# A change to a kernel

A Trainium2 kernel in raw Bass. Each change is traced through the code before it is run; then its result is given, and at the end why.

## The inputs

From the reference program:

~~~python
D_MODEL = 1024
BATCH = 1
SEQ = 512
DEPTH = 2
CHUNK = 64
N_META = 16
Q_BLOCK = 128
EPS = 1e-5
N_A_LAYERS = DEPTH // 2
N_B_LAYERS = DEPTH - N_A_LAYERS
DIFF_HEAD_DIM = 64
DIFF_HEADS = D_MODEL // (2 * DIFF_HEAD_DIM)
DIFF_V_DIM = 2 * DIFF_HEAD_DIM
ROPE_THETA = 500000.0
ROT_DIM = DIFF_HEAD_DIM // 4
MLA_HEADS = D_MODEL // 64
MLA_NOPE = 64
MLA_ROPE = 32
MLA_V = 64
Q_LORA = 3 * D_MODEL // 8
KV_LORA = D_MODEL // 4
MLA_ROPE_THETA = 10000.0
D_FF = 128 * ((8 * D_MODEL // 3 + 127) // 128)
CONV_W = 3
DEPTH_2 = 1
CONV_WIDTH = D_MODEL
CONV_K = 3
HEAD_DIM = 64
N_Q_HEADS = 8
N_KV_HEADS = 2
GQA_GROUP = N_Q_HEADS // N_KV_HEADS
WINDOW = 128
BLOCK = WINDOW
ROPE_THETA_2 = 10000.0
Q_WIDTH = N_Q_HEADS * HEAD_DIM
KV_WIDTH = N_KV_HEADS * HEAD_DIM
D_FF_2 = 2816
FFN_CONV_K = 3
IN_SIZES = (CONV_WIDTH, CONV_WIDTH, CONV_WIDTH, Q_WIDTH, KV_WIDTH, KV_WIDTH, D_MODEL, D_MODEL)
IN_WIDTH = sum(IN_SIZES)
IN_SPLITS = tuple(int(c) for c in np.cumsum(IN_SIZES)[:-1])
def setup_inputs(seed=0):
    out = dict(first_inputs(seed))
    for name, value in second_inputs(seed + 1).items():
        if name != "x":
            out[name + "_2"] = value
    return out
def setup_inputs(seed=0):
    import zlib
    import numpy as np
    out = dict(_drawn_inputs(seed))
    spreads = {}
    factors = {'kv_norm': 8.0,
     'kv_a_norm': 8.0,
     'b_attn_norm': 8.0,
     'b_q_a_norm': 8.0,
     'ffn_conv_b': 7.058,
     'norm_mix_w_2': 2.924,
     'b_attn_out_2': 44.136,
     'sinks_2': 43.346,
     'norm_ffn_w_2': 13.546,
     'ffn_conv_b_2': 18.775,
     'norm_final_w_2': 8.3,
     'b_in_2': 3.637}
    for name, (base, spread) in spreads.items():
        noise = np.random.default_rng([zlib.crc32(name.encode()), seed]).standard_normal(out[name].shape)
        drawn = base * np.exp(spread * noise) if base else spread * noise
        out[name] = __import__('jax').numpy.asarray(drawn.astype(out[name].dtype))
    for name, factor in factors.items():
        out[name] = (out[name] * factor).astype(out[name].dtype)
    return out
~~~

## The kernel

This version passes the check below. Parts that the changes do not touch are left out, as marked.

~~~python
from contextlib import ExitStack
import numpy as np
import concourse.bass as bass
from concourse import mybir
F32 = mybir.dt.float32
F32R = mybir.dt.float32r
I32 = mybir.dt.int32
ALU = mybir.AluOpType
ACT = mybir.ActivationFunctionType
AX = mybir.AxisListType
P = 128
D = 1024
KD = D // P
META = 16
SEQ = 512
T1 = META + SEQ
T2 = SEQ
T3 = SEQ + 4
CH = T1 // 2
HEADS_A = 8
HEADS_B = 16
PAIRS = HEADS_B // 2
NOPE, ROPE = 64, 32
QB = 96
KKV = 2
KQ = 3
# ... lines 27 to 35 left out
J_A = 0
J_WO = J_A + 4 * HEADS_A
# ... lines 38 to 50 left out
TL_WO = 0
# ... lines 52 to 69 left out
N_A, N_SUB, N_F0, N_DD, N_KV, N_KQ, N_BO, N_FIN1, N_MIX, N_F2, N_FIN2 = 0, 1, 9, 10, 11, 12, 13, 14, 15, 16, 17
ACC = {N_F0: 1, N_DD: 10, N_KV: 19, N_KQ: 20, N_BO: 22, N_FIN1: 31, N_MIX: 40, N_F2: 49, N_FIN2: 58}
SQ = {N_A: 0, N_SUB: 8, N_F0: 16, N_DD: 24, N_KV: 32, N_KQ: 34, N_BO: 37, N_FIN1: 45, N_MIX: 53, N_F2: 61, N_FIN2: 69}
X_A, X_F0, X_KV, X_CKV, X_CQ, X_F1, X_C, X_AO, X_F2 = 0, 8, 16, 24, 26, 29, 37, 45, 49
G_WO, G_F0, G_DQ, G_BO, G_F1, G_CO, G_MX, G_F2 = 0, 8, 30, 38, 46, 68, 76, 84
# ... lines 75 to 131 left out
def wait(eng, semaphore, value):
    if not isinstance(value, int) or value > 0:
        eng.wait_ge(semaphore, value)
def program(nc, x_t, stream, params, positions, out):
    tabs_dram = nc.inline_tensor(rotary_tables(), "rotary_tables").ap()
    consts_dram = nc.inline_tensor(shape_constants(), "shape_constants").ap()
    with ExitStack() as ctx:
        def sb(name, shape, dt=F32):
            return ctx.enter_context(nc.sbuf_tensor(name, shape, dt))
        def sem(name):
            return ctx.enter_context(nc.semaphore(name))
# ... lines 143 to 148 left out
        g_hi = sb("g_hi", [P, KD, T1], F32R)
        g_lo = sb("g_lo", [P, KD, T1], F32R)
        par = sb("par", [P, NPAR])
        cst = sb("cst", [P, 3 * P + 2])
        ones = sb("ones", [P, P])
        small = sb("small", [P, 128])
        acc = sb("acc", [P, T1])
        r = sb("r", [P, T1])
        sq = sb("sq", [P, 2, T1])
# ... lines 158 to 170 left out
        o_buf = carve(KD * T1).rearrange("p (k t) -> p k t", k=KD)
# ... lines 172 to 174 left out
        cos_r = carve(T1)
        sin_r = carve(T1)
# ... lines 177 to 237 left out
        sums = small[:, 8:16]
# ... lines 239 to 242 left out
        sub_gain = small[:, 32:33]
        eps = small[:, 33:34]
# ... lines 245 to 257 left out
        ps = ctx.enter_context(nc.psum_tensor("ps", [P, 8, 512], F32))
# ... lines 259 to 270 left out
        chunk_taken = sem("chunk_taken")
# ... lines 272 to 291 left out
        sq_ready = sem("sq_ready")
        acc_step = sem("acc_step")
        ss_ready = sem("ss_ready")
        ln_done = sem("ln_done")
        r_ready = sem("r_ready")
        xh_done = sem("xh_done")
        x_ready = sem("x_ready")
        gh_done = sem("gh_done")
        g_ready = sem("g_ready")
# ... lines 301 to 306 left out
        qk_ready = sem("qk_ready")
# ... lines 308 to 312 left out
        exp_done = sem("exp_done")
# ... lines 314 to 318 left out
        o_taken = sem("o_taken")
        sub_step = sem("sub_step")
# ... lines 321 to 385 left out
        def output_b(h, idx):
            rows = slice(64 * (idx % 2), 64 * (idx % 2) + 64)
            nq = unit(idx)[1]
            bank = (2, 2, 3, 3, 3)[idx] if h + 1 < HEADS_B else (4, 4, 7, 7, 7)[idx]
# ... lines 390 to 398 left out
        def piece_end(piece):
            if closes_half(piece):
                return half_done, J_P + half_of(piece) + 1
            n = PIECES.index(piece)
# ... lines 403 to 407 left out
        def _(sp):
# ... lines 409 to 417 left out
            with sp.Fori(0, HALVES // 4 - 1) as i:
# ... lines 419 to 429 left out
        def _(pool):
            def lo_part(j, i=0):
                pool.wait_ge(hi_ready, j + 1 + 4 * i)
                wait(pool, half_done, j - 3 + 4 * i)
                for c in range(0, HW, HW // LO_CUTS):
                    cols = slice(c, c + HW // LO_CUTS)
                    last = nc.gpsimd.tensor_tensor(w_lo[:, j % 4, cols], w_raw[:, j % 4, cols],
                                                   w_hi[:, j % 4, cols].bitcast(F32), ALU.subtract)
# ... lines 438 to 443 left out
            with pool.Fori(0, HALVES // 4 - 1) as i:
# ... lines 445 to 450 left out
            for m, c in ((0, 0), (0, 256), (1, 0)):
                hm = h[:, m, META + c:META + c + 256]
                nc.gpsimd.tensor_tensor(hm, hm, acc[:, c:c + 256], ALU.mult).then_inc(fin_pool, 1)
        @block.tensor
        def _(pe):
            def passes(out_ap, j, b, xh, xl, k, cols, first, last):
                s, c = j % 4, slice(b * P, (b + 1) * P)
                nc.tensor.matmul(out_ap, w_hi[:, s, c], xh[:, k, cols], start=first, stop=False)
                nc.tensor.matmul(out_ap, w_hi[:, s, c], xl[:, k, cols], start=False, stop=False)
                return nc.tensor.matmul(out_ap, w_lo[:, s, c], xh[:, k, cols], start=False, stop=last)
            def tile(j, tl, blocks, xh, xl, T, ready, i=0):
                pe.wait_ge(lo_ready, j + 1 + 4 * i)
                wait(pe, tile_taken, tl - 1 + 4 * i)
                for bank, t0, n in chunks(T):
                    for b in range(blocks):
                        if ready and not bank:
                            pe.wait_ge(ready[0], ready[1] + b + 1)
# ... lines 468 to 480 stand in the diff
            def tile_pair(j, tl, blocks, xh, xl, T, ready, begun=False):
                if not begun:
                    for m in range(2):
                        for n in range(len(chunks(T))):
                            pair_blocks(j, tl, m, n, blocks, xh, xl, T, ready)
                pe.wait_ge(ready[0], ready[1] + blocks)
                for m in range(2):
                    for bank, t0, n in chunks(T):
                        last = passes(ps[:, 2 * ((j + m) % 2) + bank, 0:n], j + m, blocks - 1, xh, xl, blocks - 1,
                                      slice(t0, t0 + n), False, True)
                    last.then_inc(half_done, 1)
            def tiles(j, tl, n, blocks, xh, xl, T, ready, after_first=None, paired=False, begun=False):
                done = 0
                if paired:
                    tile_pair(j, tl, blocks, xh, xl, T, ready, begun)
                    done = 2
                if after_first:
                    tile(j, tl, blocks, xh, xl, T, ready)
                    after_first()
                    done = 1
                turns = (n - done) // 4
                if turns > 1 and tl > 1:
                    with pe.Fori(0, turns) as i:
                        for m in range(4):
                            tile(j + done + m, tl + done + m, blocks, xh, xl, T, ready, i)
# ... lines 506 to 515 stand in the diff
                for n, g in enumerate(GROUPS):
                    tiles(j, tl, 2 * g, KD, x_hi, x_lo, T, (x_ready, x0),
                          None if n else lambda: norm_sum(ACC[norm] + 9, T))
                    j, tl = j + 2 * g, tl + 2 * g
                    tiles(j, tl, KD, g, g_hi, g_lo, T, (g_ready, g0), paired=True)
                    j, tl, g0 = j + KD, tl + KD, g0 + g
            def first_sum(k):
                pe.wait_ge(sq_ready, k + 1)
                for bank, t0, n in chunks(T1):
                    last = nc.tensor.matmul(ps[:, 6 + bank, 0:n], ones[:, :], o_buf[:, k, t0:t0 + n],
                                            start=k == 0, stop=k == KD - 1)
                if k == KD - 1:
                    last.then_inc(ss_ready, 1)
            def piece_a(hd, p):
                m, c = divmod(p, 2)
                wait(pe, chunk_taken, 6 * hd + p - 1)
                for k in range(KD):
                    b = KD * m + k
                    if not c and (k == 0 or b % 6 == 0):
                        pe.wait_ge(lo_ready, J_A + 4 * hd + b // 6 + 1)
                    if isinstance(hd, int) and hd == 0 and p == 0:
                        pe.wait_ge(x_ready, X_A + k + 1)
                    last = passes(ps[:, c, 0:CH], J_A + b // 6, b % 6, x_hi, x_lo, k,
                                  slice(c * CH, c * CH + CH), k == 0, k == KD - 1)
                    if isinstance(hd, int) and hd == 0 and p == 0 and k < KD - 3:
                        first_sum(k + 3)
                    if c and (b % 6 == 5):
                        last.then_inc(half_done, 1)
                if p < 5:
                    last.then_inc(chunk_done, 1)
            def scores(hd, turn, idx):
                t, nq, q0 = unit(idx)
                if idx == 0:
                    pe.wait_ge(qk_ready, 2 * hd + 2)
                wait(pe, exp_done, 5 * hd + idx)
# ... lines 551 to 559 left out
            def transposes(hd, turn, idx):
# ... lines 561 to 565 left out
                if idx == 0:
                    pe.wait_ge(v_ready, hd + 1)
                    wait(pe, o_taken, u)
# ... lines 569 to 571 left out
                bank, c = (6, t * P) if t < 4 else (7, 0)
                last = nc.tensor.transpose(ps[:, bank, c:c + P], pb[:, 0:P], ident)
                last.then_inc(t_done, 1)
            def values(hd, turn, idx):
                t, nq, _ = unit(idx)
                u = 5 * hd + idx
                up, par_ = (turn + idx) % 2, turn % 2
                pe.wait_ge(pt_ready, u + 1)
                wait(pe, o_taken, u)
                o = ps[:, 7, P:P + nq]
                for b in range(t):
                    nc.tensor.matmul(o, v_tok[:, par_, b * P:b * P + P], pt[:, up, b * P:b * P + nq],
                                     start=b == 0, stop=False)
                nc.tensor.matmul(o, v_meta[:, par_, 0:P], pt_meta[:, up, 0:nq],
                                 start=t == 0, stop=True).then_inc(pv_done, 1)
            def value_transposes(hd, par_):
                pe.wait_ge(chunk_taken, 6 * hd + 6)
                wait(pe, pt_ready, 5 * hd)
                wait(pe, o_taken, 5 * hd)
# ... lines 591 to 593 left out
            def value_group(n):
                b, c = divmod(n, 2)
                t0, nt = (META + P * b, P) if b < 4 else (0, META)
                cols = slice(512 * c, 512 * c + 512)
                wait(pe, v_group_taken, n - 1)
                for k in range(KKV):
                    s, o = (J_B + k) % 4, ps[0:nt, 4 + n % 2, :]
                    nc.tensor.matmul(o, x_hi[:, k, t0:t0 + nt], w_hi[:, s, cols], start=k == 0, stop=False)
                    nc.tensor.matmul(o, x_lo[:, k, t0:t0 + nt], w_hi[:, s, cols], start=False, stop=False)
# ... lines 603 to 607 left out
            def piece_b(piece):
                kind, j = piece[0], J_P + half_of(piece)
                wait(pe, piece_taken, PIECES.index(piece))
                pe.wait_ge(lo_ready, j + 1)
                pe.wait_ge(x_ready, X_CKV + (KKV if kind == "k" else KKV + KQ))
                n, b0, k0 = {"k": (KKV, 0, 0), "q": (KQ, KKV, KKV), "r": (KQ, KKV + KQ, KKV)}[kind]
# ... lines 614 to 617 left out
                last.then_inc(piece_end(piece)[0], 1)
# ... lines 619 to 656 left out
            def head_b(h):
                more = h + 1 < HEADS_B
                def output_blocks(m, n):
                    pair_blocks(J_BO, TL_BO, m, n, KD, g_hi, g_lo, T3, (g_ready, G_BO))
# ... lines 661 to 663 left out
                if h == HEADS_B - 2:
                    fills = [None, lambda: output_blocks(0, 0)]
                elif not more:
                    fills = [lambda: output_blocks(0, 1), lambda: output_blocks(1, 0)]
                fills += [None] * (2 - len(fills))
                transposes_b(h, 0), transposes_b(h, 1)
                if more:
# ... lines 671 to 675 left out
                if more:
                    for idx in range(2, 5):
                        scores_of_b(h + 1, idx)
                for idx in range(2, 5):
                    transposes_b(h, idx)
                values_of_b(h, 0, 1).then_inc(pv_done_b, 2)
                if fills[1]:
                    fills[1]()
                values_of_b(h, 2, 3)
# ... lines 685 to 712 stand in the diff
            for k in range(3):
                first_sum(k)
            for p in range(6):
                piece_a(0, p)
# ... lines 717 to 732 stand in the diff
                tile(J_DD + m, TL_DD + m, KD, xh, xl, T1, ready)
                if m == 0:
                    norm_sum(ACC[N_DD] + 9, T1)
                if m == 2:
                    norm_sum(ACC[N_KV] + 1, T1)
            pe.wait_ge(lo_ready, J_B + KKV)
            pe.wait_ge(x_ready, X_CKV + KKV)
            for n in range(3):
                value_group(n)
            norm_sum(ACC[N_KQ] + 2, T1)
# ... lines 743 to 756 left out
            tiles(J_BO, TL_BO, KD, KD, g_hi, g_lo, T3, (g_ready, G_BO), paired=True, begun=True)
            ffn(J_F1, TL_F1, X_F1, G_F1, T3, N_BO)
            for m in range(TILES_C):
                tile(J_C + m, TL_C + m, KD, x_hi, x_lo, T2, (x_ready, X_C))
                if m == 0:
                    norm_sum(ACC[N_FIN1] + 17, T2)
                    norm_sum(ACC[N_FIN1] + 18, T2, acc2, bank0=7)
# ... lines 764 to 806 left out
            pe.wait_ge(acc_step, ACC[N_FIN2] + KD)
            nc.tensor.matmul(ps[:, 6, 0:T2], ones[:, :], acc[:, 0:T2], start=True, stop=False)
            pe.wait_ge(sq_ready, SQ[N_FIN2] + KD)
            nc.tensor.matmul(ps[:, 6, 0:T2], ones[:, :], sq[:, 1, 0:T2], start=False, stop=True).then_inc(ss_ready, 1)
        @block.vector
        def _(dve):
            V = nc.vector
            def square_sum(m, norm, T, i=0):
                dve.wait_ge(sq_ready, SQ[norm] + m + 1 + 4 * i)
                dve.wait_ge(acc_step, ACC[norm] + m + 1 + 4 * i)
                V.tensor_tensor(acc[:, 0:T], acc[:, 0:T], sq[:, m % 2, 0:T], ALU.add).then_inc(acc_step, 1)
            def clear_acc(norm):
                wait(dve, ss_ready, norm)
                V.memset(acc[:, :], 0.0).then_inc(acc_step, 1)
# ... lines 821 to 823 left out
            def operand(m, hm, g, x0, T, i=0):
                V.tensor_scalar(x_hi[:, m + 4 * i, 0:T], hm, g, None, ALU.mult).then_inc(xh_done, 1)
                dve.wait_ge(xh_done, x0 + m + 1 + 4 * i)
                V.scalar_tensor_tensor(x_lo[:, m + 4 * i, 0:T], hm, g, x_hi[:, m + 4 * i, 0:T].bitcast(F32),
                                       ALU.mult, ALU.subtract).then_inc(x_ready, 1)
            def parts(src, hi, lo, done, count, ready):
                V.tensor_copy(hi, src).then_inc(done, 1)
                dve.wait_ge(done, count + 1)
                V.tensor_tensor(lo, src, hi.bitcast(F32), ALU.subtract).then_inc(ready, 1)
# ... lines 833 to 854 left out
            def ffn_pair(j, tl, jj, f, layer, g0, T, i=0):
# ... lines 856 to 873 left out
                dve.wait_ge(g_ready, g0 + 2 * i)
# ... lines 875 to 879 left out
            def last_residual1(j, tl, T):
                steps, squares = ACC[N_FIN1], SQ[N_FIN1]
                clear_acc(N_FIN1)
                V.memset(acc2, 0.0).then_inc(acc_step, 1)
                for m in range(KD):
# ... lines 885 to 889 left out
                    for n, (total, part) in enumerate(((acc[:, 0:T2], sq[:, m % 2, 0:T2]), (acc2, sq2[:, m % 2, :]))):
                        dve.wait_ge(sq_ready, squares + 2 * m + n + 1)
                        dve.wait_ge(acc_step, steps + 2 + 2 * m + n)
                        V.tensor_tensor(total, total, part, ALU.add).then_inc(acc_step, 1)
# ... lines 894 to 907 left out
            def first_residual1(j, tl, T):
                steps = angle_steps()
                dve.wait_ge(pos_loaded, 16)
                for m in range(KD):
# ... lines 912 to 914 left out
                    for n in range(3 * m, min(3 * m + 3, len(steps))):
                        wait(dve, ang_step, n)
                        steps[n]().then_inc(ang_step, 1)
            def ffn(j, tl, layer, g0, T, norm, norm_next, gain=None, x0=0, Tn=None):
                f = 0
                V.memset(a_pad[:, 0:2], 0.0).then_inc(hid_step, 1)
                dve.wait_ge(r_ready, norm + 1)
# ... lines 922 to 939 left out
            def rotate(rows, cols, dst, steps):
                V.tensor_tensor(swapped[rows, cols], swapped[rows, cols], sin_r[rows, cols], ALU.mult).then_inc(rot_step, 1)
                dve.wait_ge(rot_step, steps + 1)
                V.tensor_tensor(dst, dst, swapped[rows, cols], ALU.add).then_inc(qk_ready, 1)
            def piece_a(hd, par_, p):
                m, c = divmod(p, 2)
                cols = slice(c * CH, c * CH + CH)
                if p < 5:
                    dve.wait_ge(chunk_done, 5 * hd + p + 1)
                else:
                    dve.wait_ge(half_done, J_A + 4 * hd + 4)
                src = ps[:, c, 0:CH]
                if m == 2:
                    V.tensor_tensor(vt_buf[:, cols], src, r[:, cols], ALU.mult).then_inc(chunk_taken, 1)
                    return
                dst = (k_buf, q_buf)[m]
                if not c:
                    wait(dve, qk_ready, 2 * hd + m)
                V.tensor_tensor(dst[:, par_, cols], src, cos_r[:, cols], ALU.mult).then_inc(rot_step, 1)
                V.stream_shuffle(swapped[:, cols], src, SWAP8).then_inc(chunk_taken, 1)
                if c:
                    dve.wait_ge(chunk_taken, 6 * hd + p + 1)
                    dve.wait_ge(rot_step, 6 * hd + 3 * m + 2)
                    rotate(slice(0, P), slice(0, T1), dst[:, par_, :], 6 * hd + 3 * m + 2)
# ... lines 964 to 974 left out
            def combine(hd, turn, idx):
                t, nq, _ = unit(idx)
                u, slot, nk = 5 * hd + idx, prob_slot(turn, idx), META + P * t
                dve.wait_ge(exp_done, u + 1)
                rec = recips[0:nq, slot:slot + 2]
                V.reciprocal(rec, sums[0:nq, slot:slot + 2]).then_inc(comb_step, 1)
# ... lines 981 to 987 left out
            def take_output(hd, turn, idx):
                t, nq, q0 = unit(idx)
                dve.wait_ge(pv_done, 5 * hd + idx + 1)
                V.tensor_copy(o_buf[:, hd, q0:q0 + nq], ps[:, 7, P:P + nq]).then_inc(o_taken, 1)
# ... lines 992 to 1012 left out
            def output_parts(p):
                dve.wait_ge(o_taken_b, 10 * p + 10)
                parts(o_b[:, p % 2, tok(T3)], g_hi[:, p, 0:T3], g_lo[:, p, 0:T3], gh_done, G_BO + p, g_ready)
            def rotate_queries(g):
                src = ps[:, 0:2, 0:CH]
                dve.wait_ge(*piece_end(("r", g)))
                wait(dve, rope_placed, 4 * g)
                V.stream_shuffle(cut(swapped[:, :], T1), src, SWAP16).then_inc(rope_step, 1)
                V.tensor_tensor(cut(rot_b, T1), src, cut(cos_t[:, :], T1), ALU.mult).then_inc(piece_taken, 1)
# ... lines 1022 to 1026 left out
            def head_b(h):
                more = h + 1 < HEADS_B
# ... lines 1029 to 1032 left out
                if more:
                    maximum_b(h + 1, 0), maximum_b(h + 1, 1)
                if h and h % 2 == 0:
                    output_parts(h // 2 - 1)
                if h % 4 == 2 and h + 2 < HEADS_B:
                    rotate_queries((h + 2) // 4)
                if more:
                    scale_b(h + 1, (0, 1))
# ... lines 1041 to 1067 stand in the diff
                nxt(piece_a, 5)
# ... lines 1069 to 1075 stand in the diff
            V.tensor_tensor(gain_c, par[:, PAR["final_norm"]:PAR["final_norm"] + KD],
                            par[:, PAR["norm_mix"]:PAR["norm_mix"] + KD], ALU.mult).then_inc(gain_c_made, 1)
            dve.wait_ge(gain_c_made, 1)
            V.memset(acc[:, :], 0.0).then_inc(acc_step, 1)
            for m in range(KD):
                dve.wait_ge(x_loaded[m // 2], 16)
                scaled_operand(m, "a_attn_norm", X_A, T1)
            lam = par[:, PAR["lam"]:PAR["lam"] + 256].rearrange("p (a b d) -> p a b d", a=2, b=2)
# ... lines 1084 to 1087 left out
            V.tensor_scalar(sub_gain, pcol("a_sub"), 1.0 - LAM_INIT, None, ALU.mult).then_inc(lam_step, 1)
            dve.wait_ge(lam_exp_done, 1)
            V.scalar_tensor_tensor(neg_lam, lam_exp[:, 1:2], -LAM_INIT, lam_exp[:, 0:1], ALU.add,
                                   ALU.subtract).then_inc(lam_step, 1)
            dve.wait_ge(tab_loaded, 32)
            dve.wait_ge(r_ready, N_A + 1)
            V.tensor_tensor(cos_r, cos_t, r[:, :], ALU.mult).then_inc(tabs_made, 1)
            V.tensor_tensor(sin_r, sin_t, r[:, :], ALU.mult).then_inc(tabs_made, 1)
            dve.wait_ge(tabs_made, 2)
            dve.wait_ge(lam_step, 4)
# ... lines 1098 to 1111 stand in the diff
            def query_operand(m):
                g = pcol("b_attn_norm", m)
                V.tensor_scalar(g_hi[:, m, :], h[:, m, :], g, None, ALU.mult).then_inc(gh_done, 1)
                dve.wait_ge(gh_done, G_DQ + m + 1)
                V.scalar_tensor_tensor(g_lo[:, m, :], h[:, m, :], g, g_hi[:, m, :].bitcast(F32), ALU.mult,
                                       ALU.subtract).then_inc(g_ready, 1)
            rope = slice(NOPE, QB)
            def take_latent(m, i):
# ... lines 1120 to 1122 left out
            def norm_latent(i, gain, rms, sem_value, count):
                dve.wait_ge(r_ready, sem_value)
# ... lines 1125 to 1127 left out
                parts(latent[:, i, :], x_hi[:, i, :], x_lo[:, i, :], xh_done, X_CKV + count, x_ready)
            for m in range(4):
                query_operand(m)
            dve.wait_ge(r_ready, N_DD + 1)
# ... lines 1132 to 1134 left out
            wait(dve, ss_ready, N_KV)
            dve.wait_ge(sq_ready, SQ[N_KV] + 2)
            V.tensor_tensor(acc[:, :], sq[:, 0, :], sq[:, 1, :], ALU.add).then_inc(acc_step, 1)
# ... lines 1138 to 1159 left out
            wait(dve, ss_ready, N_KQ)
            dve.wait_ge(sq_ready, SQ[N_KQ] + 2)
            V.tensor_tensor(acc[:, :], sq[:, 0, :], sq[:, 1, :], ALU.add).then_inc(acc_step, 1)
            dve.wait_ge(sq_ready, SQ[N_KQ] + 3)
            dve.wait_ge(acc_step, ACC[N_KQ] + 1)
            V.tensor_tensor(acc[:, :], acc[:, :], sq[:, 0, :], ALU.add).then_inc(acc_step, 1)
# ... lines 1166 to 1179 left out
            dve.wait_ge(r_ready, N_FIN1 + 1)
            dve.wait_ge(ss_ready, N_MIX + 1)
# ... lines 1182 to 1184 left out
            dve.wait_ge(r_ready, N_MIX + 1)
# ... lines 1186 to 1189 left out
            def rotate2(m):
# ... lines 1191 to 1202 left out
                for g in range(2):
                    src = slice(64 * g, 64 * g + 64)
                    for e in range(2):
                        last = V.tensor_tensor(k2[64 * e:64 * e + 64, g, :], cc_val[src, :], swapped2[src, :], ALU.add)
                last.then_inc(k2q2_ready, 1)
            def mix(jj, cx):
# ... lines 1209 to 1218 left out
                else:
                    dve.wait_ge(y_ready, 9 + 3 * jj)
                    dve.wait_ge(g_ready, G_CO + jj)
# ... lines 1222 to 1292 left out
            for m in range(KD):
# ... lines 1294 to 1297 left out
                dve.wait_ge(g_ready, G_MX + m)
# ... lines 1299 to 1304 left out
            dve.wait_ge(r_ready, N_FIN2 + 1)
# ... lines 1306 to 1313 left out
        def _(act):
            A = nc.scalar
# ... lines 1316 to 1321 left out
            def hi_part(j, i=0, stride=4):
                if isinstance(j, int) and j >= HALVES:
                    return
                act.wait_ge(raw_loaded[j % 4], 16 * (j // 4 + 1) + 4 * stride * i)
                wait(act, half_done, j - 3 + stride * i)
                A.activation(w_hi[:, j % 4, :], w_raw[:, j % 4, :], ACT.Copy).then_inc(hi_ready, 1)
            def square(src, k, sq0, taken, steps, T, i=0):
                act.wait_ge(*taken)
                wait(act, *steps)
                A.activation(sq[:, k % 2, 0:T], src, ACT.Square).then_inc(sq_ready, 1)
            def inverse_rms(norm, features, T, dst, bank0=6, mean=None, last=False):
                if mean is None:
                    act.wait_ge(ss_ready, norm + 1)
                    src = ps[:, bank0, 0:T2] if T == T2 else ps[:, bank0:bank0 + 2, 0:T // 2]
                else:
                    act.wait_ge(factor_step, 2)
                    src = mean
                A.activation(cut(dst[:, 0:T], T), src, ACT.Ln, bias=eps, scale=1.0 / features).then_inc(ln_done, 1)
                act.wait_ge(ln_done, norm + 1)
                A.activation(ps[:, 7, 0:T] if last else dst[:, 0:T], dst[:, 0:T], ACT.Exp,
                             scale=-0.5).then_inc(r_ready, 1)
            def residual(j, tl, T, norm=None):
                if j + KD + 3 <= HALVES:
                    with act.Fori(0, KD // 4) as i:
                        for m in range(4):
                            hi_part(j + m + 3, i)
                            if norm is not None:
                                square(h[:, m + 4 * i, tok(T)], m, SQ[norm], (tile_taken, tl + m + 1 + 4 * i),
                                       (acc_step, ACC[norm] + m + 4 * i), T)
                else:
                    for m in range(KD):
                        hi_part(j + m + 3)
                        square(h[:, m, tok(T)], m, SQ[norm], (tile_taken, tl + m + 1), (acc_step, ACC[norm] + m), T)
                        if m < 2:
                            A.activation(h[:, m, META:T1], h[:, m, META:T1], ACT.Copy,
                                         scale=pcol("final_norm2", m)).then_inc(gained, 1)
            def last_residual1(j, tl):
                for m in range(KD):
                    hi_part(j + m + 3)
                    act.wait_ge(tile_taken, tl + m + 1)
                    act.wait_ge(acc_step, ACC[N_FIN1] + max(2 * m, 2))
                    hm = h[:, m, META:T1]
                    A.activation(sq[:, m % 2, 0:T2], hm, ACT.Square).then_inc(sq_ready, 1)
                    A.activation(sq2[:, m % 2, :], hm, ACT.Square, scale=pcol("final_norm", m)).then_inc(sq_ready, 1)
            def ffn(j, tl, layer, T, norm, norm_next, Tn=None):
                f, pair0 = 0, FF * layer
                for n, g in enumerate(GROUPS):
                    if n == 0:
                        inverse_rms(norm, D, T, r)
                        act.wait_ge(hid_step, pair0 + layer + 1)
                    with act.Fori(0, g // 2) as i:
                        for q in range(2):
# ... lines 1374 to 1377 left out
                            A.activation(conv[:, 0:T], a_pad[:, 0:T], ACT.Identity,
                                         bias=par[:, bass.ds(b + 2 * i, 1)],
                                         scale=par[:, bass.ds(o + 2 * i, 1)]).then_inc(conv_start, 1)
                            act.wait_ge(conv_step, 2 * pair + 2 + 4 * i)
                            act.wait_ge(hid_step, pair + layer + 1 + 2 * i)
                            A.activation(silu[:, 0:T], conv[:, 0:T], ACT.Silu).then_inc(silu_ready, 1)
# ... lines 1384 to 1387 left out
                    if layer == 1 and n == 1:
                        act.wait_ge(ang_step, 18)
                        A.activation(sin2, red, ACT.Sin).then_inc(tab2_made, 1)
                        A.activation(cos2, pos_f, ACT.Sin).then_inc(tab2_made, 1)
# ... lines 1392 to 1396 left out
            def exps(hd, turn, idx):
# ... lines 1398 to 1401 left out
                for m in range(2):
                    b, c = s_base(idx, m), slot + m
                    last = A.activation(prob_of(c)[0:nq, 0:nk], flat[0:nq, b:b + nk], ACT.Exp,
                                        bias=neg_max[0:nq, c:c + 1], accum_out=sums[0:nq, c:c + 1])
                last.then_inc(exp_done, 1)
            def take_transposed(hd, turn, idx):
                t, nq, _ = unit(idx)
                u, up = 5 * hd + idx, (turn + idx) % 2
                act.wait_ge(t_done, u + 1)
                wait(act, pv_done, u - 1)
                if t:
                    A.activation(pt[:, up, 0:t * P], ps[:, 6, 0:t * P], ACT.Copy)
                bank, c = (6, t * P) if t < 4 else (7, 0)
                A.activation(pt_meta[0:META, up, 0:nq], ps[0:META, bank, c:c + nq], ACT.Copy).then_inc(pt_ready, 1)
            def take_values(hd, par_):
# ... lines 1417 to 1428 stand in the diff
                for idx in range(5):
                    if idx == 4 or not more:
                        take_transposed(hd, par_, idx)
                    if idx < 4:
                        exps(hd, par_, idx + 1)
                        if more:
# ... lines 1435 to 1446 stand in the diff
                nt = P if b < 4 else META
                act.wait_ge(*((v_group_done, n + 1) if n < 9 else (half_done, J_P)))
                if n == 8:
                    act.wait_ge(zeros_set, 1)
                A.activation(v_block(b)[0:nt, 512 * c:512 * c + 512], ps[0:nt, 4 + n % 2, :],
                             ACT.Copy).then_inc(v_group_taken, 1)
            def take_piece(piece):
                kind, p = piece
                buf = k_b if kind == "k" else q_b
                act.wait_ge(*piece_end(piece))
                wait(act, s_done_b, 5 * (2 * p - 2))
                for h in (2 * p, 2 * p + 1):
                    last = A.activation(cut(buf[rows_b(h), h % 4, :], T1), ps[rows_b(h), 0:2, 0:CH], ACT.Copy,
                                        scale=96.0 ** -0.25)
                last.then_inc(piece_taken, 1)
            def place_rope(h):
                act.wait_ge(rope_summed, h // 4 + 1)
                wait(act, s_done_b, 5 * (h - 3))
                A.activation(q_b[rope_rows_b(h), h % 4, :], rot_b[ROPE * (h % 4):ROPE * (h % 4) + ROPE, :],
                             ACT.Copy).then_inc(rope_placed, 1)
            def exps_b(h, idx):
# ... lines 1468 to 1471 left out
                A.activation(prob_b[idx][0:nq, 0:s.shape[1]], s, ACT.Exp, bias=neg_max_b[0:nq, c:c + 1],
                             accum_out=sums_b[0:nq, c:c + 1]).then_inc(exp_done_b, 1)
            def take_transposed_b(h, idx):
                act.wait_ge(t_done_b, 5 * h + idx + 1)
                wait(act, pv_done_b, 5 * (h - 1) + group_end(idx))
                A.activation(pt_b[idx], transposed_b(idx), ACT.Copy).then_inc(pt_ready_b, 1)
            def take_rest_b(h):
                act.wait_ge(t_done_b, 5 * h + 5)
                wait(act, pv_done_b, 5 * h)
                A.activation(pt_rest[:, 0:512], ps[:, 5, :], ACT.Copy)
                A.activation(pt_rest[:, 512:768], ps[:, 6, 0:256], ACT.Copy).then_inc(pt_ready_b, 3)
            def head_b(h):
                more = h + 1 < HEADS_B
                take_transposed_b(h, 0), take_transposed_b(h, 1)
                if more:
                    exps_b(h + 1, 0), exps_b(h + 1, 1)
                take_rest_b(h)
                pieces = [p for p in pieces_in(h) if p[0] != "r"]
                if pieces and h % 4 != 2:
                    take_piece(pieces[0])
                if more:
# ... lines 1493 to 1496 left out
                if pieces and h % 4 == 2:
                    take_piece(pieces[0])
                if h % 4 == 2 and h + 2 < HEADS_B:
                    place_rope(h + 3)
                if h % 4 == 3 and more:
# ... lines 1502 to 1504 left out
                elif h % 2 == 0 and h < 14:
# ... lines 1506 to 1508 left out
            for m in range(KD):
                act.wait_ge(x_loaded[m // 2], 16)
                A.activation(o_buf[:, m, :], h[:, m, :], ACT.Square).then_inc(sq_ready, 1)
                if m == 1:
                    hi_part(0)
            hi_part(1), hi_part(2)
            act.wait_ge(lam_step, 2)
            A.activation(lam_exp, lam_dot, ACT.Exp).then_inc(lam_exp_done, 1)
            inverse_rms(N_A, D, T1, r)
            for j in range(3, 7):
                hi_part(j)
            act.wait_ge(blocks_clear, 1)
# ... lines 1521 to 1539 stand in the diff
            inverse_rms(N_DD, D, T1, r)
            for m, k in ((0, 0), (1, 1), (2, None), (3, 2), (4, 3), (5, 4)):
                if m:
                    hi_part(J_DD + m + 3)
                if k is not None:
                    norm = N_KV if k < KKV else N_KQ
                    kk = k if k < KKV else k - KKV
                    free = ACC[N_KV] if k < KKV else ACC[N_KQ] + (kk == 2)
                    square(latent[:, k, :], kk, 0, (tile_taken, TL_DD + m + 1), (acc_step, free), T1)
                if m == 2:
                    inverse_rms(N_KV, KKV * P, T1, r_lat)
            for n in range(3):
                take_group(n)
            inverse_rms(N_KQ, KQ * P, T1, r)
# ... lines 1554 to 1560 left out
            A.activation(k_b[NOPE:QB, 2, :], k_b[NOPE:QB, 0, :], ACT.Copy)
            A.activation(k_b[0:ROPE, 1, :], k_b[NOPE:QB, 0, :], ACT.Copy)
            A.activation(k_b[0:ROPE, 3, :], k_b[NOPE:QB, 0, :], ACT.Copy).then_inc(krope_placed, 1)
# ... lines 1564 to 1579 left out
            for m in range(TILES_C):
                hi_part(J_C + m + 3)
                if m == 0:
                    inverse_rms(N_FIN1, D, T2, r)
                    inverse_rms(N_MIX, D, T2, r2, mean=mean2)
                for u in range(8):
                    if m == unit2_at(u) + 3:
# ... lines 1587 to 1589 left out
                        A.activation(pt2[:, kb:, :], ps[:, 6 + kb:8, :], ACT.Copy).then_inc(pt2_ready, 1)
                    if m == unit2_at(u) + 1:
                        k0 = 0 if u % 4 else P
                        act.wait_ge(max2_step, 4 * u + 4)
                        for i in range(4):
                            last = A.activation(prob2[:, i, k0:], prob2[:, i, k0:], ACT.Exp, bias=neg2[:, i:i + 1],
                                                accum_out=sum2[:, i:i + 1])
                        last.then_inc(exp2_done, 1)
                        A.activation(sink_exp, sink_arg, ACT.Exp).then_inc(sink_done, 1)
                if m == 4:
                    act.wait_ge(vt2_done, 1)
                    A.activation(v2, ps[:, 3, :].rearrange("p (b n) -> p b n", b=4), ACT.Copy).then_inc(v2_ready, 1)
# ... lines 1602 to 1605 left out
                elif m == 1:
# ... lines 1607 to 1617 left out
                A.activation(dst, y_val[:, m % 2, :], func, bias=pcol("b_in", m)).then_inc(y_ready, 1)
# ... lines 1619 to 1629 left out
            A.activation(acc[:, 0:T2], r[:, 0:T2], ACT.Exp, scale=-0.5).then_inc(r_copied, 1)
# ... lines 1631 to 1659 left out
def weight_stream(i):
    qkv = i["a_w_qkv"][0]
    halves = []
    for hd in range(HEADS_A):
        blocks = [qkv[k * P:(k + 1) * P, D * part + P * hd:D * part + P * hd + P]
# ... lines 1665 to 1676 left out
    for p in range(PAIRS):
        parts = [keys[:, 2 * p:2 * p + 2], queries[:, 2 * p:2 * p + 2, 0:NOPE]]
# ... lines 1679 to 1729 left out
~~~

## The check

Each version is built for the chip and then run in the instruction-level simulator with its race detector on. The run must end, and the outputs must be finite and agree with the reference within bounds. A version can fail by a data race, a semaphore race, a deadlock, NaN or inf, wrong values, a read of memory that it has not written, or a refusal by the build. The simulator fills memory that was never written with NaN and refuses most reads of bytes that still belong to an earlier tile.

## Change 1, to the kernel above

~~~diff
--- before.py
+++ after.py
@@ -468,13 +468,13 @@
                         last = passes(ps[:, 2 * (j % 2) + bank, 0:n], j, b, xh, xl, b, slice(t0, t0 + n),
                                       b == 0, b == blocks - 1)
                 last.then_inc(half_done, 1)
-            def pair_blocks(j, tl, m, n, blocks, xh, xl, T, ready):
+            def pair_blocks(j, tl, m, n, blocks, xh, xl, T, ready, b0=0, b1=KD):
                 bank, t0, width = chunks(T)[n]
-                if not n:
+                if not n and not b0:
                     pe.wait_ge(lo_ready, j + m + 1)
                     wait(pe, tile_taken, tl + m - 1)
-                for b in range(blocks - 1):
-                    if not m and not n:
+                for b in range(b0, min(b1, blocks - 1)):
+                    if not m:
                         pe.wait_ge(ready[0], ready[1] + b + 1)
                     passes(ps[:, 2 * ((j + m) % 2) + bank, 0:width], j + m, b, xh, xl, b, slice(t0, t0 + width),
                            b == 0, False)
@@ -506,10 +506,10 @@
                     done += 4 * turns
                 for m in range(done, n):
                     tile(j + m, tl + m, blocks, xh, xl, T, ready)
-            def norm_sum(steps, T, src=acc, semaphore=acc_step, bank0=6):
+            def norm_sum(steps, T, src=acc, semaphore=acc_step, bank0=6, stride=1):
                 pe.wait_ge(semaphore, steps)
                 for bank, t0, n in chunks(T):
-                    last = nc.tensor.matmul(ps[:, bank0 + bank, 0:n], ones[:, :], src[:, t0:t0 + n],
+                    last = nc.tensor.matmul(ps[:, bank0 + stride * bank, 0:n], ones[:, :], src[:, t0:t0 + n],
                                             start=True, stop=True)
                 last.then_inc(ss_ready, 1)
             def ffn(j, tl, x0, g0, T, norm):
@@ -685,28 +685,36 @@
                 values_of_b(h, 4).then_inc(pv_done_b, 3)
                 if not more:
                     output_blocks(1, 1)
-            def sub_sum(n, bank0):
-                pe.wait_ge(r_ready, N_SUB + n - (bank0 > 0))
-                norm_sum(SQ[N_SUB] + n + 1, T1, sq[:, n % 2, :], sq_ready, bank0)
-            def head_a(hd, par_, more=True):
+            def sub_sum(n, par_, bank0=2, stride=2):
+                pe.wait_ge(r_ready, N_SUB + n)
+                pe.wait_ge(exp_done, 5 * n + 11 if bank0 == 2 else 5 * HEADS_A)
+                norm_sum(SQ[N_SUB] + n + 1, T1, sq[:, par_, :], sq_ready, bank0, stride)
+            def output_blocks(m, n, b0, b1):
+                pair_blocks(J_WO, TL_WO, m, n, KD, g_hi, g_lo, T1, (g_ready, G_WO), b0, b1)
+            def head_a(hd, par_, more=True, sums=True):
                 def step(f, idx):
                     f(hd, par_, idx)
-                def piece(p):
-                    if more:
-                        piece_a(hd + 1, p)
-                    elif p != 4:
-                        sub_sum(min(p, 4), 0)
                 for idx in range(5):
                     if idx < 4:
                         step(scores, idx + 1)
                     elif more:
                         scores(hd + 1, 1 - par_, 0)
                     step(transposes, idx)
-                    piece((0, 1, 2, 3, 5)[idx])
+                    if more:
+                        piece_a(hd + 1, (0, 1, 2, 3, 5)[idx])
+                    elif idx == 0:
+                        output_blocks(0, 0, 0, 5)
+                        sub_sum(HEADS_A - 2, 1 - par_)
+                    elif idx < 3:
+                        output_blocks(0, idx % 2, 0 if idx == 1 else 5, 5 if idx == 1 else 6)
+                    elif idx == 3:
+                        output_blocks(0, 1, 5, 6)
                     step(values, idx)
-                    if idx == 3:
-                        piece(4)
+                    if more and idx == 3:
+                        piece_a(hd + 1, 4)
                 if more:
+                    if sums:
+                        sub_sum(hd - 1, 1 - par_)
                     value_transposes(hd + 1, 1 - par_)
             pe.wait_ge(consts_set, 1)
             pe.wait_ge(cst_loaded, 16)
@@ -717,16 +725,19 @@
             scores(0, 0, 0)
             pe.wait_ge(blocks_clear, 1)
             value_transposes(0, 0)
-            head_a(0, 0)
-            with pe.Fori(0, (HEADS_A - 2) // 2) as i:
+            head_a(0, 0, sums=False)
+            head_a(1, 1)
+            with pe.Fori(0, (HEADS_A - 4) // 2) as i:
                 for n in range(2):
-                    head_a(2 * i + 1 + n, (1 + n) % 2)
+                    head_a(2 * i + 2 + n, n)
+            head_a(HEADS_A - 2, 0)
             pe.wait_ge(chunk_taken, 6 * HEADS_A)
             head_a(HEADS_A - 1, 1, more=False)
             pe.wait_ge(o_taken, 5 * HEADS_A)
-            for n in range(5, HEADS_A):
-                sub_sum(n, 4 + 2 * (n % 2 == 0))
-            tiles(J_WO, TL_WO, KD, KD, g_hi, g_lo, T1, (g_ready, G_WO), paired=True)
+            output_blocks(0, 0, 6, 7), output_blocks(0, 1, 6, 7)
+            sub_sum(HEADS_A - 1, 1, 4, 1)
+            output_blocks(1, 0, 0, 7), output_blocks(1, 1, 0, 7)
+            tiles(J_WO, TL_WO, KD, KD, g_hi, g_lo, T1, (g_ready, G_WO), paired=True, begun=True)
             ffn(J_F0, TL_F0, X_F0, G_F0, T1, N_F0)
             for m in range(6):
                 xh, xl, ready = (x_hi, x_lo, (x_ready, X_KV)) if m < 3 else (g_hi, g_lo, (g_ready, G_DQ))
@@ -1041,27 +1052,30 @@
                     for idx in range(2, 5):
                         maximum_b(h + 1, idx)
                 take_output_b(h, 0), take_output_b(h, 1)
-            def sub_norm(n):
+            def sub_scale(n):
                 dve.wait_ge(r_ready, N_SUB + n + 1)
-                V.scalar_tensor_tensor(o_buf[:, n, :], o_buf[:, n, :], sub_gain, (cos_r, sin_r)[n % 2],
+                V.scalar_tensor_tensor(o_buf[:, n, :], o_buf[:, n, :], sub_gain, acc[:, :],
                                        ALU.mult, ALU.mult).then_inc(sub_step, 1)
+            def sub_hi(n):
                 dve.wait_ge(sub_step, n + 1)
-                parts(o_buf[:, n, :], g_hi[:, n, :], g_lo[:, n, :], gh_done, G_WO + n, g_ready)
-            def head_a(hd, par_, more=True):
+                V.tensor_copy(g_hi[:, n, :], o_buf[:, n, :]).then_inc(gh_done, 1)
+            def sub_lo(n):
+                dve.wait_ge(gh_done, G_WO + n + 1)
+                V.tensor_tensor(g_lo[:, n, :], o_buf[:, n, :], g_hi[:, n, :].bitcast(F32),
+                                ALU.subtract).then_inc(g_ready, 1)
+            def head_a(hd, par_, more=True, norms=True):
                 def nxt(f, *a):
                     if more:
                         f(hd + 1, 1 - par_, *a)
-                def sub_norm_of(n):
-                    if not more:
-                        sub_norm(n)
                 for idx in range(4):
                     maximum(hd, par_, idx + 1)
-                    if idx:
-                        sub_norm_of(idx - 1)
+                    if norms and idx < 3:
+                        (sub_scale, sub_hi, sub_lo)[idx](hd - 2)
                     combine(hd, par_, idx + 1)
                     nxt(piece_a, idx)
                     take_output(hd, par_, idx)
-                sub_norm_of(3)
+                    if not more and idx > 1:
+                        (sub_scale, sub_hi)[idx - 2](hd - 1)
                 nxt(piece_a, 4)
                 if more:
                     maximum(hd + 1, 1 - par_, 0)
@@ -1069,7 +1083,6 @@
                 take_output(hd, par_, 4)
                 if more:
                     combine(hd + 1, 1 - par_, 0)
-                sub_norm_of(4)
             V.memset(ones[:, :], 1.0)
             V.memset(eps, EPS).then_inc(consts_set, 1)
             dve.wait_ge(par_loaded, 16)
@@ -1098,14 +1111,16 @@
             for p in range(6):
                 piece_a(0, 0, p)
             maximum(0, 0, 0), combine(0, 0, 0)
-            head_a(0, 0)
-            with dve.Fori(0, (HEADS_A - 2) // 2) as i:
+            head_a(0, 0, norms=False)
+            head_a(1, 1, norms=False)
+            with dve.Fori(0, (HEADS_A - 4) // 2) as i:
                 for n in range(2):
-                    head_a(2 * i + 1 + n, (1 + n) % 2)
+                    head_a(2 * i + 2 + n, n)
+            head_a(HEADS_A - 2, 0)
             head_a(HEADS_A - 1, 1, more=False)
+            sub_lo(HEADS_A - 2)
             dve.wait_ge(o_taken, 5 * HEADS_A)
-            for n in range(5, HEADS_A):
-                sub_norm(n)
+            sub_scale(HEADS_A - 1), sub_hi(HEADS_A - 1), sub_lo(HEADS_A - 1)
             residual(J_WO, TL_WO, T1, N_F0, "ffn_norm0", X_F0)
             ffn(J_F0, TL_F0, 0, G_F0, T1, N_F0, N_DD, "kv_norm", X_KV)
             dve.wait_ge(half_done, J_DD)
@@ -1417,12 +1432,19 @@
                 act.wait_ge(vt_done, hd + 1)
                 A.activation(v_tok[:, par_, :], ps[:, 6, :], ACT.Copy)
                 A.activation(v_meta[0:META, par_, :], ps[0:META, 7, 0:P], ACT.Copy).then_inc(v_ready, 1)
-            def sub_square(n):
-                square(o_buf[:, n, :], n, 0, (o_taken, 5 * n + 5), (ss_ready, N_SUB + n - 1), T1)
-            def sub_rms(n):
-                wait(act, sub_step, n - 1)
-                inverse_rms(N_SUB + n, P, T1, (cos_r, sin_r)[n % 2], 0 if n < 5 else 4 + 2 * (n % 2 == 0))
+            def sub_square(n, par_):
+                square(o_buf[:, n, :], par_, 0, (o_taken, 5 * n + 5), (ss_ready, N_SUB + n - 1), T1)
+            def sub_rms(n, bank0=2, stride=2):
+                act.wait_ge(sub_step, n)
+                act.wait_ge(ss_ready, N_SUB + n + 1)
+                for c in range(2):
+                    last = A.activation(acc[:, c * CH:c * CH + CH], ps[:, bank0 + c * stride, 0:CH], ACT.Ln, bias=eps,
+                                        scale=1.0 / P)
+                last.then_inc(ln_done, 1)
+                act.wait_ge(ln_done, N_SUB + n + 1)
+                A.activation(acc[:, :], acc[:, :], ACT.Exp, scale=-0.5).then_inc(r_ready, 1)
             def head_a(hd, par_, j, i=0, more=True):
+                sums = not isinstance(hd, int) or hd
                 def hi_next(n):
                     if more:
                         hi_part(j + 3 + n, i, 8)
@@ -1435,12 +1457,15 @@
                             take_transposed(hd, par_, idx)
                     elif more:
                         exps(hd + 1, 1 - par_, 0)
-                    if not more:
-                        sub_rms(idx)
-                        sub_square(idx + 2)
+                    if sums and idx == 0:
+                        sub_square(hd - 1, 1 - par_)
+                        if not more:
+                            sub_rms(hd - 1)
                     if idx != 1:
                         hi_next((0, None, 1, 2, 3)[idx])
                 if more:
+                    if sums:
+                        sub_rms(hd - 1)
                     take_values(hd + 1, 1 - par_)
             def take_group(n):
                 b, c = divmod(n, 2)
@@ -1521,19 +1546,17 @@
             exps(0, 0, 0)
             take_values(0, 0)
             head_a(0, 0, 4)
-            with act.Fori(0, (HEADS_A - 2) // 2) as i:
+            head_a(1, 1, 8)
+            with act.Fori(0, (HEADS_A - 4) // 2) as i:
                 for n in range(2):
-                    head_a(2 * i + 1 + n, (1 + n) % 2, 8 + 4 * n, i)
-            act.wait_ge(qk_ready, 2 * HEADS_A)
-            sub_square(0), sub_square(1)
+                    head_a(2 * i + 2 + n, n, 12 + 4 * n, i)
+            head_a(HEADS_A - 2, 0, 28)
             head_a(HEADS_A - 1, 1, 0, more=False)
             act.wait_ge(tabs_made, 2)
             act.dma_start(cos_t, tabs_dram[2]).then_inc(tab2_loaded, 16)
             act.dma_start(sin_t, tabs_dram[3]).then_inc(tab2_loaded, 16)
-            for n in range(5, HEADS_A):
-                if n + 2 < HEADS_A:
-                    sub_square(n + 2)
-                sub_rms(n)
+            sub_square(HEADS_A - 1, 1)
+            sub_rms(HEADS_A - 1, 4, 1)
             residual(J_WO, TL_WO, T1, N_F0)
             ffn(J_F0, TL_F0, 0, T1, N_F0, N_DD)
             hi_part(J_DD + 3)
~~~

### Trace

1. Hunks in order.
 - `pair_blocks`: gains `b0`, `b1`; `lo_ready`/`tile_taken` waits only when `not n and not b0`; `ready` waits now also for n=1.
 - `norm_sum`: gains `stride`, so its two chunks go to banks `bank0` and `bank0 + stride`.
 - PE `sub_sum`/`output_blocks`/`head_a`: per-head sub-norm sums in PSUM banks 2 and 4, gated by `r_ready`, `exp_done`, `sq_ready`; WO blocks in banks 0 to 3 inside the last head.
 - PE driver: heads 0, 1, a loop over 2 to 5, then 6 and 7; `begun=True` for WO.
 - DVE `sub_scale`, `sub_hi`, `sub_lo`: `o_buf`, `acc`, `g_hi`, `g_lo`; semaphores `sub_step`, `gh_done`, `g_ready`; driver reshaped likewise.
 - ACT `sub_square`/`sub_rms`: `sq`, `acc`, `ln_done`, `r_ready`, spread over heads; driver reshaped likewise.

2. `pair_blocks` defaults. With `b1=KD`=8 and `blocks`=8, `min(b1, blocks - 1)` is 7, so b runs 0 to 6 as before. The extra n=1 waits repeat thresholds that n=0 met. For WO, `J_WO` is 32, so m=0 uses banks 0,1 and m=1 banks 2,3. Coverage for m=0: blocks 0-4, then 5, then 6, on both n; for m=1, 0-6. `tile_pair` adds block 7. Every block is counted once, and only b=0 carries `start`.

3. Are banks 0,1 free when the last head starts WO? `pe.wait_ge(chunk_taken, 6 * HEADS_A)` is 48, meaning every `piece_a` chunk was read by DVE. Closed.

4. Are g blocks 0 to 4 ready at the last head's idx 0? Head hd on DVE runs `sub_scale`, `sub_hi`, `sub_lo` on hd-2; head 6 finishes block 4, giving `g_ready` 5. `ready[1] + b + 1` for b=4 is 0+5. That is met before DVE's head 7, so nothing there holds PE.

5. Semaphore values for the sums. `N_SUB`=1. For n=0 in head 1: `r_ready` 1 comes from `inverse_rms(N_A...)`; `sq_ready` must reach SQ[N_SUB]+1 = 9, the eight initial squares plus `sub_square(0)`. The sum raises `ss_ready` to 2, and `sub_rms(0)` waits N_SUB+0+1 = 2. Agreement.

6. Reuse of `acc`. `sub_rms(n)` waits `sub_step` ≥ n, so `sub_scale(n-1)` has read the old contents; `sub_scale(n)` waits `r_ready` n+2. Does the next norm start from a nonzero `acc`? `square_sum` waits ACC[N_F0]+1 = 2 before its first add. The initial memset gives 1, so a second increment must come first; ACC[N_DD]=10 equals 2+8 adds, matching a clear in the unprinted residual lines. The `residual` body on DVE is left out, so the counts are what supports this.

7. Reuse of `sq`. `sub_square(n)` writes slot `par_` after `ss_ready` ≥ n, so sum n-1 is finished and the slot of n-2 is free. `o_taken` 5n+5 covers all five units of head n. Both thresholds hold up.

8. Banks 2 and 4 against the scores. In head hd the sum n=hd-1 waits `exp_done` 5n+11 = 5hd+6, which is five units for each of heads 0 to hd plus unit 0 of head hd+1. ACT issues `exps(hd + 1, 1 - par_, 0)` at idx 4, before `sub_rms(hd - 1)`, so it can be met. Head 1: 11. Head 4: 26. Head 6, n=5: 36, which is `exps(7, ., 0)`. All reachable.
 Does `scores(hd + 1, ., 1)` overwrite banks 2 or 4 before ACT's Ln reads them? Its printed wait is `exp_done` 5(hd+1)+1, already met. `s_base` and the score output lines are left out, so the banks of unit 1 are unseen and this stays undecided.

9. Now the last head's sum. PE at hd=7, idx 0 runs `scores(7, ., 1)`, `transposes(7, ., 0)`, `output_blocks(0, 0, 0, 5)`, then `sub_sum(HEADS_A - 2, 1 - par_)`, so n=6 with default `bank0`=2. The line is `pe.wait_ge(exp_done, 5 * n + 11 if bank0 == 2 else 5 * HEADS_A)`. The threshold is 5*6+11 = 41.

10. How high can `exp_done` go? The only printed increment is `last.then_inc(exp_done, 1)`, one per `exps` call. Calls: `exps(0, 0, 0)`, four per head for units 1 to 4, and one `exps(hd + 1, ., 0)` per head with `more`: 1 + 32 + 7 = 40. Is there an offset elsewhere? `scores` waits 5*hd+idx and `combine` waits `u + 1` with u = 5*hd+idx, so the count starts at 0 and ends at 40. The later attention uses `exp_done_b`. The other branch itself writes `5 * HEADS_A` = 40 as the full count. So 41 is never reached.

11. Could something move on regardless? ACT in head 7 at idx 0 does `take_transposed(7, ., 0)`, `exps(7, ., 1)` (count 37), `sub_square(6, ...)`, then `sub_rms(6)`, which has `act.wait_ge(ss_ready, N_SUB + n + 1)` = 8. `ss_ready` is at 7 after sum 5, and the eighth increment is the PE matmul held at 41. So ACT stops at 37 and issues no further `exps`. PE's `values(7, ., 0)` lies behind the same wait; DVE's `take_output(7, ., 0)` needs it through `pv_done`. The Trainium skill, "Debugging Trainium Hangs", names an unsatisfiable set of semaphore waits as a usual cause of kernel-level hangs.

12. Remaining places. The final `sub_sum(HEADS_A - 1, 1, 4, 1)` would wait for 40 and use banks 4,5, clear of the m=1 group in banks 2,3. Operands are legal: ACT reads PSUM and writes SBUF fp32, and DVE reads SBUF; GpSimd is not involved. The final sum and the m=1 group come after the stop.

13. Weighing. The wait for 41 against a total of 40 stops PE on every schedule, with ACT held by `ss_ready` 8. The possible bank overlap of step 8 rests on unseen lines and the passing structure of units, so it ranks below the certain stop. The forecast is a hang in head 7, before any output is written.

Verdict before the run: it deadlocks (chance of passing: 3 in 100).

### Result

The version deadlocked.

~~~text
DeadlockException: Deadlock detected!
simulate(): machine quiescent with 20 timeline(s) still parked — deadlock:
  core 0 I-13761: parked on SemWait { wait: SyncWait { sync_type: semaphore, id: 164, ant_name: Some("pv_done"), wait_mode: sem_ge_imm, wait_value: Some(36), wait_reg: None }, receive_overhead_ns: 7 }
  core 0 I-1755: parked on SemWait { wait: SyncWait { sync_type: semaphore, id: 159, ant_name: Some("exp_done"), wait_mode: sem_ge_imm, wait_value: Some(41), wait_reg: None }, receive_overhead_ns: 12 }
  core 0 I-17919: parked on SemWait { wait: SyncWait { sync_type: semaphore, id: 140, ant_name: Some("ss_ready"), wait_mode: sem_ge_imm, wait_value: Some(8), wait_reg: None }, receive_overhead_ns: 8 }
[cut]
~~~

## Trying a fix

Steps 9 to 11 found it: the message's I-1755 waits for `exp_done` 41 against a total of 40, and I-17919 waits for `ss_ready` 8. `pv_done` 36 waits for `values(7, ., 0)` behind the first. Count 37, after `exps(7, ., 1)`, is reachable; step 8's open read of the sum gets a guard as well.

~~~diff
--- before.py
+++ after.py
@@ -686,8 +686,9 @@
                 if not more:
                     output_blocks(1, 1)
-            def sub_sum(n, par_, bank0=2, stride=2):
+            def sub_sum(n, par_, bank0=2, stride=2, units=11):
                 pe.wait_ge(r_ready, N_SUB + n)
-                pe.wait_ge(exp_done, 5 * n + 11 if bank0 == 2 else 5 * HEADS_A)
+                pe.wait_ge(exp_done, 5 * n + units if bank0 == 2 else 5 * HEADS_A)
                 norm_sum(SQ[N_SUB] + n + 1, T1, sq[:, par_, :], sq_ready, bank0, stride)
+                pe.wait_ge(ln_done, N_SUB + n + 1)
             def output_blocks(m, n, b0, b1):
                 pair_blocks(J_WO, TL_WO, m, n, KD, g_hi, g_lo, T1, (g_ready, G_WO), b0, b1)
@@ -705,5 +706,5 @@
                     elif idx == 0:
                         output_blocks(0, 0, 0, 5)
-                        sub_sum(HEADS_A - 2, 1 - par_)
+                        sub_sum(HEADS_A - 2, 1 - par_, units=7)
                     elif idx < 3:
                         output_blocks(0, idx % 2, 0 if idx == 1 else 5, 5 if idx == 1 else 6)
~~~

For n=6 the threshold becomes 37, which ACT reaches before `sub_square(6)` and `sub_rms(6)`; scores already issued have then been read. The added `ln_done` wait keeps later scores off banks 2 and 4 until `Ln` has read them. It makes no cycle, since `sub_rms` needs only the sum and earlier DVE work. A fault hidden behind the deadlock, likely in left-out lines that use `acc`, `sq` or `cos_r`, is the main risk. Chance of passing: 72 in 100.

The patched version passed the check.

The run confirms that count 37 is reachable and that no fault hidden by the deadlock remains in the simulator; the patched version was not run on a chip. The threshold cures the fault. The `ln_done` guard rests on left-out score lines, was not tested alone, and gives up overlap: after the final sum in banks 4 and 5 it also holds `output_blocks(1, 0, 0, 7)`, which uses bank 2.

## Why change 1 failed

A wait for at least a count can be met only if the semaphore's increments can reach that count. The rule comes from the code's arithmetic: with n = 6 the formula counts through unit 0 of head n + 2, which is head 8 and does not exist.

Before the change `sub_sum` had no `exp_done` wait. Inside the last head its sums used banks 0 and 1, behind `chunk_taken` 48, with an `r_ready` wait before each reuse. A chip would hang too: the Trainium skill on hangs names unsatisfiable semaphore waits.

The trace in hindsight. Steps 9 to 11 decided it, and they hold.

Step 7 is false: "after `ss_ready` ≥ n, so sum n-1 is finished". The first norm gives 1 and sum k raises the count to k + 2, so n shows only that sum n-2 is finished; sum n-1 brings n + 1. Its conclusion that the slot of n-2 is free stands.

Step 1 is also false where it says "WO blocks in banks 0 to 3 inside the last head": every `output_blocks` call in `head_a` has m = 0, so banks 0 and 1, and the m = 1 blocks in banks 2 and 3 come after the head, behind `pe.wait_ge(o_taken, 5 * HEADS_A)`. The verdict does not rest on it.

Step 8 left a possible overlap of banks 2 and 4 undecided because `s_base` and the score output lines are left out. The pass does not settle it: the patched version keeps these banks but makes PE wait for `Ln`, so the overlap cannot occur there. Step 6 rested partly on the left-out residual body.

To carry over. When a wait formula is reused at another place, such as a peeled last head, evaluate it there. Compare it with the total number of increments that the semaphore can receive, and with those that can arrive without anything behind the wait: here ACT stops at 37 until the sum is done, so 38 to 40 would hang as well.
